# A change to a kernel

A Trainium2 kernel in Tile. Each change is traced through the code before it is run; then its result is given, and at the end why.

## The inputs

From the reference program:

~~~python
D_MODEL = 2048
BATCH = 1
SEQ = 256
DEPTH = 2
N_MEM = 256
N_MIXERS = 2
N_DIFF_LAYERS = (DEPTH + 1) // 2
N_MLA_LAYERS = DEPTH // 2
ROPE_THETA = 500000.0
Q_BLOCK = 128
EPS = 1e-6
DA_HEAD_DIM = 128
DA_HEADS = D_MODEL // (2 * DA_HEAD_DIM)
DA_ROT = DA_HEAD_DIM // 4
MLA_NOPE = 128
MLA_ROPE = 64
MLA_V = 128
MLA_HEADS = D_MODEL // MLA_V
MLA_Q_LORA = D_MODEL // 4
MLA_KV_LORA = D_MODEL // 4
CA_HEADS = 4
CA_HEAD_DIM = 128
D_FF = 4 * D_MODEL
kernel_name = "hybrid_diffattn_mla_memxattn_sqrelu"
_drawn_inputs = setup_inputs
def setup_inputs(seed: int = 0) -> dict:
    key = jax.random.key(seed)
    ks = jax.random.split(key, 22)
    D = D_MODEL
    return {
        "x": _normal(ks[0], (BATCH, SEQ, D), 1.0),
        "mem": _normal(ks[1], (BATCH, N_MEM, D), 1.0),
        "positions": jnp.broadcast_to(jnp.arange(SEQ, dtype=jnp.int32), (BATCH, SEQ)),
        "attn_norm": _gain(ks[2], (DEPTH, D)),
        "cross_norm": _gain(ks[3], (DEPTH, D)),
        "mlp_norm": _gain(ks[4], (DEPTH, D)),
        "mem_norm": _gain(ks[5], (D,)),
        "final_norm": _gain(ks[6], (D,)),
        "da_wqkv": _normal(ks[7], (N_DIFF_LAYERS, D, 3 * D), D ** -0.5),
        "da_lambda": _normal(ks[8], (N_DIFF_LAYERS, 4, DA_HEAD_DIM), 0.1),
        "da_subln": _gain(ks[9], (N_DIFF_LAYERS, 2 * DA_HEAD_DIM)),
        "da_wo": _normal(ks[10], (N_DIFF_LAYERS, D, D), D ** -0.5),
        "mla_wdown": _normal(ks[11], (N_MLA_LAYERS, D, MLA_Q_LORA + MLA_KV_LORA + MLA_ROPE), D ** -0.5),
        "mla_q_norm": _gain(ks[12], (N_MLA_LAYERS, MLA_Q_LORA)),
        "mla_kv_norm": _gain(ks[13], (N_MLA_LAYERS, MLA_KV_LORA)),
        "mla_wuq": _normal(ks[14], (N_MLA_LAYERS, MLA_Q_LORA, MLA_HEADS * (MLA_NOPE + MLA_ROPE)), MLA_Q_LORA ** -0.5),
        "mla_wukv": _normal(ks[15], (N_MLA_LAYERS, MLA_KV_LORA, MLA_HEADS * (MLA_NOPE + MLA_V)), MLA_KV_LORA ** -0.5),
        "mla_wo": _normal(ks[16], (N_MLA_LAYERS, MLA_HEADS * MLA_V, D), (MLA_HEADS * MLA_V) ** -0.5),
        "ca_wq": _normal(ks[17], (DEPTH, D, CA_HEADS * CA_HEAD_DIM), D ** -0.5),
        "ca_wkv": _normal(ks[18], (DEPTH, D, 2 * CA_HEADS * CA_HEAD_DIM), D ** -0.5),
        "ca_wo": _normal(ks[19], (DEPTH, CA_HEADS * CA_HEAD_DIM, D), (CA_HEADS * CA_HEAD_DIM) ** -0.5),
        "mlp_wup": _normal(ks[20], (DEPTH, D, D_FF), D ** -0.5),
        "mlp_wdown": _normal(ks[21], (DEPTH, D_FF, D), D_FF ** -0.5),
    }
def setup_inputs(seed=0):
    import zlib
    import numpy as np
    out = dict(_drawn_inputs(seed))
    spreads = {}
    factors = {'cross_norm': 8.0,
     'mlp_norm': 2.703,
     'mem_norm': 8.0,
     'final_norm': 2.789,
     'da_subln': 3.83,
     'mla_q_norm': 8.0,
     'mla_kv_norm': 8.0}
    for name, (base, spread) in spreads.items():
        noise = np.random.default_rng([zlib.crc32(name.encode()), seed]).standard_normal(out[name].shape)
        drawn = base * np.exp(spread * noise) if base else spread * noise
        out[name] = __import__('jax').numpy.asarray(drawn.astype(out[name].dtype))
    for name, factor in factors.items():
        out[name] = (out[name] * factor).astype(out[name].dtype)
    return out
~~~

## The kernel

This version passes the check below. Parts that the changes do not touch are left out, as marked.

~~~python
import math
from contextlib import ExitStack, nullcontext
import numpy as np
import concourse.bass as bass
import concourse.tile as tile
from concourse import mybir
from concourse._compat import with_exitstack
F32 = mybir.dt.float32
F32R = mybir.dt.float32r
I32 = mybir.dt.int32
U16 = mybir.dt.uint16
AF = mybir.ActivationFunctionType
ALU = mybir.AluOpType
AX = mybir.AxisListType
P = 128
D = 2048
S = 256
NT = 2
CH = 512
EPS = 1e-6
WARM = 9
RAWS = 7
MLP_BLOCKS = 8
LAST = MLP_BLOCKS - 1
SEVEN = (1, 2, 3, 4, 5, 6, 7)
SPREAD = {("p1", 1), ("p5", 1), ("p6", 0), ("p6", 1), ("p2", 0), ("p2", 1), ("p7", 1)}
EVS = 7
WEAVE = "A1", "A2", "A5", "A3", "A6 B1", "A7 B2", "A4", "B5", "B3", "B6", "B7", "B4"
# ... lines 29 to 35 stand in the diff
LAMBDA_INIT = 0.8 - 0.6 * math.exp(-0.3 * 0)
SC_DA = 1.0 / math.sqrt(128)
SC_MLA = 1.0 / math.sqrt(192)
SC_CA = 1.0 / math.sqrt(128)
DA_ROT, MLA_ROPE = 32, 64
NF = DA_ROT // 2 + MLA_ROPE // 2
G_ATTN, G_CROSS, G_MLP, G_MEM, G_Q, G_KV, G_SUB, NG = 0, 32, 64, 96, 112, 116, 120, 122
C_ID, C_MASK, C_FREQ, NC_ = 0, 128, 256, 256 + NF
@with_exitstack
def trunk(ctx, tc, x, xT, xT0, mem, memT, positions, gcols, gfinal, lam_vecs, consts, W, out):
    nc = tc.nc
    def pool(name, bufs, space=None):
        kw = {"space": space} if space else {}
        return ctx.enter_context(tc.tile_pool(name=name, bufs=bufs, **kw))
    keep = pool("keep", 1)
    wraw = pool("wraw", RAWS)
    whalf = pool("whalf", 4)
    units = pool("units", 12)
    work = pool("work", 2)
    small = pool("small", 3)
    banks = pool("banks", 8, bass.MemoryType.PSUM)
    turned = pool("turned", 6, bass.MemoryType.DRAM)
    serial = [0]
    def nm(s):
        serial[0] += 1
        return f"{s}_{serial[0]}"
    def unit():
        return units.tile([P, 2, 4, S], F32R, tag="unit", name=nm("unit"))
    def bank(tag="ax"):
        return banks.tile([P, CH], F32, tag="bank", name=nm(tag))
    clock = [0.0]
    side = []
    free_banks = [4]
    class Task:
        def __init__(self, gen):
            self.gen = gen
            self.done = False
            self.waits = None
            self.ready = clock[0]
            self.serial = serial[0]
            side.append(self)
            self.step()
        def step(self):
            try:
                d = next(self.gen)
            except StopIteration:
                self.done = True
                side.remove(self)
                return
            if isinstance(d, Task):
                self.waits = d
            else:
                self.waits = None
                self.ready = clock[0] + d
        def due(self):
            if self.waits is not None:
                if not self.waits.done:
                    return math.inf
                self.waits = None
                self.ready = clock[0]
            return self.ready
    def pump():
        while True:
            now = [t for t in side if t.due() <= clock[0]]
            if not now:
                return
            min(now, key=lambda t: (t.ready, t.serial)).step()
    def need(tasks):
        for task in tasks:
            while not task.done:
                nxt = min(side, key=lambda t: (t.due(), t.serial))
                clock[0] = max(clock[0], nxt.due())
                nxt.step()
    class Held:
        def __init__(self, tile=None):
            self.held = tile
            self.tasks = []
            self.part = None
        @property
        def tile(self):
# ... lines 116 to 374 left out
    def sum_squares(acc, src, scale=1.0):
        junk = work.tile([P, CH], mybir.dt.bfloat16, tag="junk", name=nm("junk"), bufs=1)
        return nc.scalar.activation(junk[:, : src.shape[1]], src, AF.Square, scale=scale, accum_out=acc)
    def rsqrt_mean(ss, n, count, extra=None):
        r = small.tile([P, 4], F32, tag="rs", name=nm("rs"))
        nc.vector.tensor_scalar(r[:, :n], ss, 1.0 / count, EPS, ALU.mult, ALU.add)
        nc.gpsimd.tensor_tensor(r[:, :n], r[:, :n], mhalf.broadcast_to([P, n]), ALU.pow)
        return r
    def row_norm(ss, count):
        tot = small.tile([P, 1], F32, tag="tot", name=nm("tot"))
        nc.vector.tensor_reduce(tot, ss, AX.X, ALU.add)
        return rsqrt_mean(tot, 1, count)
    def times(r, c, keep_name):
        o = small.tile([P, 1], F32, tag="times", name=nm(keep_name))
        nc.vector.tensor_scalar(o, r, c, None, ALU.mult)
        return o
    class Stream:
        def __init__(self, gcol, sent=None):
            self.gcol = gcol
            self.sent = sent
            self.units = {}
            self.ss = [small.tile([P, 4], F32, tag="ss", name=nm("ss"), bufs=6) for _ in range(NT)]
        def feed(self, c, t, ps):
            if c not in self.units:
                self.units[c] = Held(unit())
            xc = xs[t][:, c * CH : (c + 1) * CH]
            def task():
                sum_squares(self.ss[t][:, c : c + 1], xc)
                yield T_ADD
                pt = transpose4(xc, ps)
                split(self.units[c], t, scaled(pt, g[:, self.gcol + 4 * c : self.gcol + 4 * c + 4]))
                yield T_TURN
            def unscaled():
                if c in self.sent:
                    with urgent():
                        there = half_words(xc)
                    yield self.sent[c]
                    pt = turned_by_dma(there)
                    yield T_SENT + T_BACK - self.sent[c]
                else:
                    yield T_ADD
                    pt = transpose4(xc, ps)
                with behind(c == 2 and casts[-7]):
                    split(self.units[c], t, pt)
                sum_squares(self.ss[t][:, c : c + 1], xc)
                yield T_TURN
            self.units[c].run(task() if self.sent is None else unscaled())
        def norms(self):
            self.rstd = [row_norm(self.ss[t], D)[:, 0:1] for t in range(NT)]
        def scales(self, scale, tag):
            need([self.normed])
            return keep2(self.rstd, scale, tag)
        def done(self):
            def task():
                for c in range(4):
                    for i in self.units[c].tasks:
                        yield i
                self.norms()
                yield 0.0
            if self.sent is None:
                self.norms()
            else:
                self.normed = Task(task())
            return [self.units[c] for c in range(4)]
    class Forms(Stream):
        def __init__(self, gcol):
            super().__init__(gcol)
            self.turning = {}
            self.raw = [raw_tile().rearrange("p (k t) -> p k t", t=P) for _ in range(NT)]
            self.forms = {}
        def form(self, key):
            if key not in self.forms:
                self.forms[key] = Held(unit().rearrange("p a k (h t) -> p a (k h) t", t=P))
            return self.forms[key]
        def halves(self, key, x, src):
            f = self.form(key)
            hi = f[:, 0, 4 * x : 4 * x + 4]
            nc.scalar.copy(hi, src)
            nc.vector.tensor_tensor(f[:, 1, 4 * x : 4 * x + 4], src, f32(hi), ALU.subtract)
        def feed(self, c, t, ps):
            xc = xs[t][:, c * CH : (c + 1) * CH]
            def task():
                if c in UP_SENT:
                    with urgent():
                        there = half_words(xc)
                    yield T_SENT
                    pt = turned_by_dma(there)
                    yield T_BACK
                else:
                    if c == 3:
                        sum_squares(self.ss[t][:, c : c + 1], xc)
                    yield T_ADD
                    pt = transpose4(xc, ps)
                rows = self.raw[t][:, 4 * c : 4 * c + 4]
                cols = g[:, self.gcol + 4 * c : self.gcol + 4 * c + 4]
                with urgent() if c in UP_SENT else nullcontext():
                    with behind(c in UP_SENT and summed[UP_SENT[c][t]]):
                        nc.vector.tensor_tensor(rows, pt, cols.unsqueeze(2).broadcast_to([P, 4, P]), ALU.mult)
                    self.halves((t, c // 2), c % 2, rows)
                if c < 3:
                    sum_squares(self.ss[t][:, c : c + 1], xc)
                yield T_TURN
            form = self.form((t, c // 2)).run(task())
            self.turning[t, c] = form.tasks[-1]
        def sum_of(self, key, inputs):
            for task in inputs:
                yield task
            for x in range(2):
                a11, a12, a21, a22 = (self.raw[t][:, 8 * h + 4 * x : 8 * h + 4 * x + 4] for t in range(NT) for h in range(2))
                o, p, q, op = {
                    "s1": (a22, a21, a22, ALU.subtract), "s2": (a22, a22, a11, ALU.subtract),
                    "s4": (a12, a12, a22, ALU.add), "s3": (a21, a11, a21, ALU.subtract),
                }[key]
                nc.vector.tensor_tensor(o, p, q, op)
                self.halves(key, x, o)
                yield T_SUM
        def done(self):
            self.rstd = [row_norm(self.ss[t], D)[:, 0:1] for t in range(NT)]
            inputs = [k for t in range(NT) for h in range(2) for k in self.forms[t, h].tasks]
            for key in ("s1", "s2", "s4", "s3"):
                task = Task(self.sum_of(key, inputs))
                self.form(key).tasks.append(task)
                inputs = [task]
            return self
        def unit_of(self, u):
            return FormUnit(self, u)
    class FormUnit:
        def __init__(self, forms, u):
            self.tiles = [forms.form((t, u // 2)) for t in range(NT)]
            self.at = 4 * (u % 2)
            self.tasks = [forms.turning[t, u] for t in range(NT)]
        def get(self, half, kk, t):
            return self.tiles[t][:, half, self.at + kk]
    summed = {}
    def add_residual(t, c, ps):
        xc = xs[t][:, c * CH : (c + 1) * CH]
        summed[c, t] = nc.vector.tensor_tensor(xc, xc, ps, ALU.add)
    def evacuate(ps, scale):
        e = work.tile([P, CH], F32, tag="ev", name=nm("ev"), bufs=EVS)
        nc.scalar.activation(e[:, : ps.shape[1]], ps, AF.Copy, scale=scale)
        return e
    def rope(view, cos, sin, heads, half):
        a, b = view[:, :, 0:half], view[:, :, half : 2 * half]
        c = cos.unsqueeze(1).broadcast_to([P, heads, half])
        s = sin.unsqueeze(1).broadcast_to([P, heads, half])
        m = [work.tile([P, heads, half], F32, tag=f"rope{i}", name=nm("rope"), padded_shape=[P, 4, 32], bufs=1) for i in range(2)]
        n = [work.tile([P, heads, half], F32, tag=f"rope{i + 2}", name=nm("rope"), padded_shape=[P, 4, 32], bufs=1) for i in range(2)]
        e = nc.gpsimd
        e.tensor_tensor(m[0], a, c, ALU.mult)
        e.tensor_tensor(m[1], b, s, ALU.mult)
        e.tensor_tensor(n[0], b, c, ALU.mult)
        e.tensor_tensor(n[1], a, s, ALU.mult)
        e.tensor_tensor(a, m[0], m[1], ALU.subtract)
        e.tensor_tensor(b, n[0], n[1], ALU.add)
    def heads_T(ps, t, scale, dst, rot=None, spare=False, given=None, by_dma=False):
        def task():
            while given and not given():
                yield 0.5
            e = evacuate(ps, scale() if given else scale)
            if rot:
                cos, sin, heads, half = rot
                rope(e.rearrange("p (h d) -> p h d", h=heads), cos, sin, heads, half)
            if by_dma:
                yield T_ROT + (14.0 if given else -3.0) if rot else 0.2
                there = half_words(e)
                yield T_SHORT
                landed = turned_by_dma(there)
                yield T_LAND
                split(dst, t, landed)
                yield T_TURN
                return
            yield T_ROT if rot else T_EV
            b = ps
            if spare:
                b = yield from side_bank()
            split(dst, t, transpose4(e, b))
            if spare:
                give_back()
            yield T_TURN
        dst.run(task())
    def values(ps, t, scale, dst):
        hi = dst[:, 0, 2 * t : 2 * t + 2, :].rearrange("p a b -> p (a b)")
        lo = dst[:, 1, 2 * t : 2 * t + 2, :].rearrange("p a b -> p (a b)")
# ... lines 558 to 682 left out
    def attend_diff(q, k, v, dst, coef, subcols, slack=0.0, sent=False):
# ... lines 684 to 694 left out
                    p0 = pr[:, 2 * i * nk : (2 * i + 1) * nk]
                    p1 = pr[:, (2 * i + 1) * nk : (2 * i + 2) * nk]
                    ai = a[:, i * nk : (i + 1) * nk]
                    nc.vector.tensor_scalar(ai, p1, rs[:, 2 * i + 1 : 2 * i + 2], None, ALU.mult)
                    nc.vector.scalar_tensor_tensor(ai, p0, rs[:, 2 * i : 2 * i + 1], ai, ALU.mult, ALU.add)
                planes = parted(a) if sent else None
            yield T_SM + 6.3 + slack
            if planes is not None:
                give_back()
                yield 2.0
                landed = turned_here(planes)
                yield T_JOIN
                pT = prob_T(joined(landed, planes), 2)
            else:
                pT = prob_T(a, 2, sb)
                give_back()
            yield T_TURN + 1.6
            if not out:
                out.append((yield from side_bank()))
            po = out[0]
            nb = nk // P
            for i, h in enumerate(heads):
                for kb in range(nb):
                    blk = slice((i * nb + kb) * P, (i * nb + kb + 1) * P)
                    mm3(
                        po[:, h * S : (h + 1) * S], pT[:, 0, blk], pT[:, 1, blk],
                        val(v, 0, kb, h * S, S), val(v, 1, kb, h * S, S), kb == 0, kb == nb - 1,
                    )
        def normed(t, blocks, out):
            for b in blocks:
                yield b
            po = out[0]
            ss = small.tile([P, 2], F32, tag="ss2", name=nm("ss2"))
            for h in range(2):
                sum_squares(ss[:, h : h + 1], po[:, h * S : (h + 1) * S])
            r = rsqrt_mean(ss, 2, S)
            os = work.tile([P, CH], F32, tag="ev", name=nm("os"), bufs=EVS)
            nc.vector.tensor_tensor(
                os.rearrange("p (h d) -> p h d", h=2), po.rearrange("p (h d) -> p h d", h=2),
                r[:, 0:2].unsqueeze(2).broadcast_to([P, 2, S]), ALU.mult,
            )
            if dst.part:
                yield T_NORM
                give_back()
                there = half_words(os)
                yield T_SHORT
                landed = turned_by_dma(there)
                yield T_LAND
                split(dst, t, scaled(landed, subcols, dst.part(t)))
                yield T_TURN
                return
            yield T_NORM + slack
            split(dst, t, scaled(transpose4(os, po), subcols))
            give_back()
            yield T_TURN
        def task():
            for i in q.tasks + k.tasks:
                yield i
            out = [[], []]
            b0 = Task(block(0, (0, 1), out[0]))
            yield 4.0
            b1 = Task(block(1, (0,), out[1]))
            n0 = Task(normed(0, [b0], out[0]))
            yield 4.0
            b2 = Task(block(1, (1,), out[1]))
            yield Task(normed(1, [b1, b2], out[1]))
            yield n0
        dst.run(task())
    def plan_k(name, n, width=CH, start=0):
        plan.extend((name, start + i, width) for i in range(n))
    def plan_rows(name, g):
        plan.extend((name, 4 * c + g, CH) for c in range(4))
    def plan_cross(l):
        plan.extend(lambda u=u: split_rows(W[f"ca_wq{l}"][u], G_CROSS + 16 * l + 4 * u) for u in range(4))
        plan_k(f"ca_wkv{l}", 4, start=4)
        plan_k(f"ca_wo{l}", 4)
    def plan_mlp(l):
        plan.extend(j for line in mlp_lines[l][:2] for item in line for j in item.jobs)
    class Chunk:
        def __init__(self, l, kind, halves, c=0, open=True, close=True):
# ... lines 775 to 781 stand in the diff
            return [Item(self, u, [job]) for u, job in enumerate(self.all)]
    class Item:
        def __init__(self, of, u, jobs):
            self.of, self.u, self.jobs = of, u, jobs
            self.early = None
    class Seven:
        kind = "seven"
        ORDER = "p1 p1 p5 p5 p6 p3 p6 p3 p2 p7 p2 p7 p4 p4".split()
        A = {"p1": (0, 0), "p2": (0, 1), "p3": "s4", "p4": (1, 1), "p5": "s1", "p6": "s2", "p7": "s3"}
        def __init__(self, l, b):
            self.l, self.b = l, b
            self.raw = {}
            self.banks = {}
        def fetch(self, i, j, x, onto=None, home=None):
            src = W[f"mlp_wup{self.l}"][4 * (2 * self.b + j) + 2 * i + x]
            if onto is not None:
                tc.keep_in_program_order(nc.gpsimd.dma_start(onto, src, accum_op=ALU.add))
                return onto
            raw = raw_tile() if home is None else home
            load(raw, src)
            return raw
        def job(self, p, x):
            def add(o, q):
                nc.vector.tensor_tensor(o, o, q, ALU.add)
            loads = {"p1": (("t", x), (0, 1)), "p6": ((22, x), (1, 1)), "p2": ((21, x), (1, 0))}
            def fetch():
                key, (i, j) = loads[p]
                if key not in self.raw:
                    home = f32(unit()).rearrange("p a k t -> p (a k t)") if p == "p1" and x == 0 and self.b < LAST - 2 else None
                    self.raw[key] = self.fetch(i, j, x, home=home)
            def run():
                r = self.raw
                if p in loads:
                    fetch()
                if p == "p1":
                    o = self.fetch(0, 0, x)
                    self.fetch(0, 0, x, r["t", x])
                elif p == "p5":
                    o = r["t", x]
                elif p == "p6":
                    o = r["t", x]
                    with behind(lows[-1]):
                        add(o, r[22, x])
                elif p == "p3":
                    o = r[22, x]
                    split = halves_of(o)
                    self.fetch(0, 1, x, o)
                    return split
                elif p == "p7":
                    o = r.pop((22, x))
                elif p == "p2":
                    o = r.pop((21, x))
                    with behind(lows[-1]):
                        add(r["t", x], o)
                else:
                    o = r.pop(("t", x))
                return halves_of(o)
            if p in loads:
                run.fetch = fetch
            return run
        def items(self):
            order = [(p, self.ORDER[:i].count(p)) for i, p in enumerate(self.ORDER)]
            return [Item(self, u, [self.job(*u)]) for u in order]
        def products(self, a, u, copied, out):
            p, x = u
            form = a.form(self.A[p])
            need(form.tasks)
            on = {"p6": "p1", "p7": "p1", "p4": "p1", "p3": "p5"}.get(p, p)
            if x == 0 and on == p:
                self.banks[p] = bank("pr")
            o = self.banks[on]
            for h, (hi, lo) in enumerate(take()):
                for k in range(2):
                    kk = 4 * x + 2 * h + k
                    wh, wl = (w[:, k * CH : (k + 1) * CH] for w in (hi, lo))
                    mmul(o, form[:, 0, kk], wh, kk == 0 and on == p, False, on != p)
                    mmul(o, form[:, 0, kk], wl, False, False, on != p)
                    mmul(o, form[:, 1, kk], wh, False, kk == 7, on != p)
                pump()
            if x == 0:
# ... lines 862 to 878 left out
    class Pair:
# ... lines 880 to 908 left out
        def job(self, p):
            def run():
# ... lines 911 to 913 left out
                assert all(i in self.steps for i in before)
# ... lines 915 to 945 left out
        def products(self, inputs, p, landed=None):
# ... lines 947 to 955 left out
            if p == "p4" and self.by_sides:
# ... lines 957 to 959 left out
                for side in range(2):
# ... lines 961 to 966 left out
                    xc = xs[row][:, col * CH + side * S : col * CH + (side + 1) * S]
                    with urgent():
                        added.append(nc.vector.tensor_tensor(xc, xc, o, op))
# ... lines 970 to 984 left out
            for t, j, op in self.ADDS[p]:
                c = self.cols[j]
                xc = xs[t][:, c * CH : (c + 1) * CH]
                with urgent(), behind(added and p == "p7" and added[-1]):
                    summed = nc.vector.tensor_tensor(xc, xc, o, op)
# ... lines 990 to 1162 left out
    def x_pieces(at, n):
        for t, c in [(t, c) for t in range(NT) for c in range(4)][at : at + n]:
            xc = xs[t][:, c * CH : (c + 1) * CH]
            load(xc, x[t * P : (t + 1) * P, c * CH : (c + 1) * CH])
            sum_squares(norm.ss[t][:, c : c + 1], xc)
    def first_norm():
        x_pieces(6, 2)
        norm.rstd = [row_norm(norm.ss[t], D)[:, 0:1] for t in range(NT)]
# ... lines 1171 to 1205 left out
    def mem_norm():
        for t in range(NT):
            ss = small.tile([P, 4], F32, tag="ss", name=nm("ss"), bufs=6)
            for c in range(4):
                mt = work.tile([P, CH], F32, tag="ev", name=nm("memrow"), padded_shape=[P, 4 * P], bufs=EVS)
                load(mt, mem[t * P : (t + 1) * P, c * CH : (c + 1) * CH])
                sum_squares(ss[:, c : c + 1], mt)
            r = row_norm(ss, D)
# ... lines 1214 to 1268 left out
                project_group(last, each=(lambda c: m.append(given_unit(memT, c, G_MEM))) if gi == 3 else None)
            if gi < 3:
                held = project(gi + 1)
            mid(gi)
            last = o
        mk = mem_keys(m)
        nxt = Stream(gcol, SENT)
        project_group(last, nxt)
        return nxt, m, mk
    def cross(l, norm, m, mk):
        a = norm.done()
        q = Held(unit())
        ps = matmul_chunk(a)
        rq = norm.scales(SC_CA, "rq")
        for t in range(NT):
            heads_T(ps[t], t, rq[t], q)
        o = Held(unit())
        mv = []
        attend4(
            lambda h, first: whole(q, mk, h, S), q.tasks + mk.tasks,
            lambda: mv[0] if mv else None, o, False,
        )
        mv.append(mem_values(m))
        return project_out([o], G_MLP + 16 * l)
    def mlp(l, norm, gnext):
        a = norm.done()
        rstd = keep2(norm.rstd, 1.0, "r1")
        hid = {}
        chunk = {}
        sums = {}
        copied = {}
        turning = {}
        def out(b, c, t, src, r, wait):
            if (b, c) not in hid:
                hid[b, c] = Held(unit())
            dst = hid[b, c]
            def task():
                nc.scalar.activation(r, src, AF.Relu, scale=rstd[t])
                nc.scalar.activation(r, r, AF.Square)
                if b < LAST and (b, c) != (0, 1):
                    mine = [half_words(r), None]
                    if b == 0:
                        yield T_STORE
                        mine[1] = turned_by_dma(mine[0])
                        yield T_LAND - 5.0
                        split_landed(dst, t, mine[1])
                        yield T_DMA
                        return
                    if (c, t) == (0, 1):
                        yield T_BATCH + (10.0 if b == LAST - 1 else 0.0)
                        for other in turning.pop(b):
                            other[1] = turned_by_dma(other[0])
                        yield T_STORE - T_BATCH
                        mine[1] = turned_by_dma(mine[0])
                    else:
                        turning.setdefault(b, []).append(mine)
                        while mine[1] is None:
                            yield 0.7
                    yield T_LAND
                    split_landed(dst, t, mine[1])
                    yield T_DMA
                    return
                yield wait
                pt = yield from side_bank()
                pt = transpose4(r, pt)
                if b < LAST or (t, c) != (1, 0):
                    split(dst, t, pt)
                if b == LAST:
                    pair.keep(t, c, pt)
                yield T_TURN
                give_back()
            dst.run(task())
        def finish_chunk(of, ps, landed):
            for t in range(NT):
                if of.kind == "up":
                    r = work.tile([P, CH], F32, tag="ev", name=nm("ev"), bufs=EVS)
                    out(*of.halves[0], t, ps[t], r, T_SQ)
                else:
                    add_residual(t, of.c, ps[t])
                    if landed:
# ... lines 1349 to 1355 stand in the diff
                of = item.of
                if item.early:
                    item.early(hid)
                if isinstance(of, Seven):
                    of.products(
                        a, item.u, copied,
                        lambda t, c, src, r, b=of.b: out(b, c, t, src, r, T_SQ + 7.0),
                    )
                    continue
                if isinstance(of, Pair):
                    of.products([hid[LAST, c] for c in range(2)], item.u, landed)
                    continue
                n = len(of.all)
                if item.u == 0:
                    if of.open:
                        sums[of.kind, of.c] = [bank("mm") for _ in range(NT)]
                    chunk["acts"] = acts_of(of)
                act = chunk["acts"][item.u]
                need(act.tasks)
                for h, (hi, lo) in enumerate(take()):
                    for t in range(NT):
                        unit_part(sums[of.kind, of.c][t], act, h, hi, lo, t, of.open and item.u == 0, of.close and item.u == n - 1)
                if item.u == n - 1 and of.close:
                    finish_chunk(of, sums.pop((of.kind, of.c)), landed)
        line, end, pair = mlp_lines[l]
        limit = free_banks[0] - 1
        free_banks[0] -= limit
        run(line)
        def last(nxt):
            left = {(c, t): 1 for c in range(4) for t in range(NT)}
            for item in end:
                if isinstance(item.of, Pair):
                    for t, j, _ in Pair.ADDS[item.u]:
                        left[item.of.cols[j], t] += 1
            def landed(c, t, ps, alone, side=None):
                if side == 0:
                    assert left[c, t] == 1
                    nxt(c, t, ps, side)
                    return
                left[c, t] -= 1
                if not left[c, t]:
                    assert alone
                    nxt(*((c, t, ps) if side is None else (c, t, ps, side)))
            run(end, landed)
            assert not any(left.values())
            free_banks[0] += limit
        if gnext is None:
            return last
        nxt = Stream(gnext)
        last(nxt.feed)
        return nxt
    da_scales = []
    hooks[1] = lambda: load(const, consts)
    hooks[2] = positions_and_lambda
    hooks[3] = lambda: x_pieces(1, 1)
    hooks[4] = lambda: x_pieces(2, 2)
    hooks[5] = lambda: (x_pieces(4, 2), tables())
    hooks[6] = first_norm
    hd = DA_ROT // 2
    def project_diff(gi):
        q, k = Held(), Held()
        for i, dst in enumerate((q, k)):
            ps = matmul_chunk(acts, by_k=gi == i == 0)
            for t in range(NT):
                heads_T(
                    ps[t], t, (lambda i=i, t=t: da_scales[i][t]) if gi == 0 else da_scales[i][t], dst, (cos[:, t, :hd], sin[:, t, :hd], 4, hd),
                    spare=gi == 3, given=(lambda: da_scales) if gi == 0 else None, by_dma=gi < 2 or (gi, i) == (2, 0),
                )
        ps = matmul_chunk(acts)
        v = unit()
        for t in range(NT):
            values(ps[t], t, da_scales[1][t], v)
        return q, k, v
    da_slacks = [0.0, 0.0, 2.0, 1.2]
    norm, m, mk = attention(
        project_diff,
        lambda h, o: attend_diff(*h, o, coef, gsub, da_slacks.pop(0), len(da_slacks) == 3),
        lambda gi: mem_norm() if gi == 1 else None,
        G_CROSS, da_pairs,
    )
# ... lines 1436 to 1448 left out
    def latent(es, gcol, sent=False):
# ... lines 1450 to 1466 left out
        for t in range(NT):
            ss = small.tile([P, 1], F32, tag="ssl", name=nm("ssl"))
            with urgent():
                sum_squares(ss, es[t])
                rs.append(rsqrt_mean(ss, 1, CH)[:, 0:1])
# ... lines 1472 to 1595 left out
    ss = [small.tile([P, 4], F32, tag="ss", name=nm("ss"), bufs=6) for _ in range(NT)]
# ... lines 1597 to 1609 left out
    def finish(c, t, ps, side=None):
# ... lines 1611 to 1613 left out
        if side == 0:
            assert n == 3
            with urgent():
                s = small.tile([P, 1], F32, tag="tot", name=nm("left"))
                sum_squares(s, xs[t][:, of], 1.0 / math.sqrt(D))
# ... lines 1619 to 1621 left out
        with urgent():
            squared = sum_squares(ss[t][:, n : n + 1], xs[t][:, of], 1.0 / math.sqrt(D))
            if n == 2:
                nc.vector.tensor_reduce(part[t], ss[t][:, :3], AX.X, ALU.add)
# ... lines 1626 to 1630 left out
        with urgent():
            r = small.tile([P, 1], F32, tag="times", name=nm("rf"))
            total = nc.vector.tensor_tensor(r, ss[t][:, 3:4], part[t], ALU.add)
# ... lines 1634 to 1656 left out
def _layout(i):
# ... lines 1658 to 1692 left out
    for l in range(2):
# ... lines 1694 to 1696 left out
        w[f"mlp_wup{l}"] = _pack(f["mlp_wup"][l])
# ... lines 1698 to 1717 left out
~~~

## The check

Each version is built for the chip and then run in the instruction-level simulator with its race detector on. The run must end, and the outputs must be finite and agree with the reference within bounds. A version can fail by a data race, a semaphore race, a deadlock, NaN or inf, wrong values, a read of memory that it has not written, or a refusal by the build. The simulator fills memory that was never written with NaN and refuses most reads of bytes that still belong to an earlier tile. Tile gives a tile its slot at its first write; tiles of one tag take their slots in the order in which the code first writes them, while other ready work may be reordered; a deadlock over slots is found when the kernel is built. The race detector takes semaphore waits and drains, with what follows from them, as order. Queue order serves between TensorE's matmuls and transposes, except in the row-tile case below; on another engine it does not order a compute instruction's write after an earlier compute instruction's read, whatever the distance. It also counts as data races, when nothing orders them, two engines on one PSUM bank and 32-partition quadrant, reads included; two matmuls from different row tiles of one tiling mode into one bank and quadrant; and two Pool instructions in which different Q7 cores both read or both write the same 16 partitions, the cores being counted from each operand's start partition. A wait on an engine's compute instruction covers its earlier compute instructions. Most reads of SBUF or PSUM bytes last written under another tensor's name are refused, padding included.

## Change 1, to the kernel above

~~~diff
--- before.py
+++ after.py
@@ -29,7 +29,8 @@
 CLOSING = "u A1 u A2 B1 u A5 B2 u B5 u A6 u A3 B6 u B3 u A7 A4 u B7 u B4"
 T_EV, T_TURN, T_ROT, T_SM, T_SQ, T_ADD, T_NORM, T_SUM, T_BATCH, T_STORE, T_LAND, T_DMA, T_SHORT = 2.6, 2.6, 12.0, 6.5, 4.4, 2.2, 7.2, 3.0, 17.0, 22.0, 7.0, 8.0, 11.0
 URGENT = 250
-UP_SENT = {0: ((1, 1), (2, 0))}
+UP_ORDER = 0, 2, 3, 1
+UP_SENT = {0: ((1, 1), (2, 0)), 1: ((3, 0), (3, 1))}
 SENT = {0: 7.0, 1: 7.0, 2: 4.0}
 T_PART, T_JOIN, T_SENT, T_BACK, T_HOME = 5.0, 4.6, 7.0, 5.0, 3.5
 NEG = -1.0e30
@@ -775,7 +776,7 @@
             self.kind, self.halves, self.c, self.open, self.close = kind, halves, c, open, close
             if kind == "up":
                 ((b, h),) = halves
-                self.all = [(f"mlp_wup{l}", 4 * (2 * b + h) + u, CH) for u in range(4)]
+                self.all = [(f"mlp_wup{l}", 4 * (2 * b + h) + u, CH) for u in UP_ORDER]
             else:
                 self.all = [(f"mlp_wdown{l}", 8 * b + 2 * c + h, CH) for b, h in halves]
         def items(self):
@@ -1349,7 +1350,7 @@
                         landed(of.c, t, ps[t], True)
         def acts_of(of):
             if of.kind == "up":
-                return [a.unit_of(u) for u in range(4)]
+                return [a.unit_of(u) for u in UP_ORDER]
             return [hid[k] for k in of.halves]
         def run(line, landed=None):
             for item in line:
~~~

### Trace

1. Hunks in order.
 - Constants: adds `UP_ORDER = 0, 2, 3, 1` and key 1 in `UP_SENT`, with `((3, 0), (3, 1))`. This moves the `Forms.feed` tasks of c=1, t=0/1 onto the DRAM turning path (pool `turned`) and moves the write of `ss[t][:, 1:2]`.
 - `Chunk.__init__`: the four `mlp_wup` block indices of an up chunk now run 0, 2, 3, 1.
 - `acts_of`: the activation units run in the same order.

2. Do weights and activations still pair? For b=0, h=0 the jobs are blocks 0, 2, 3, 1 and the units are `unit_of(0), unit_of(2), unit_of(3), unit_of(1)`. `items` numbers by position, so trip 0 pairs block 0 with unit 0, trip 1 pairs block 2 with unit 2, and trip 3 pairs block 1 with unit 1. The start flag tests `item.u == 0` and the stop flag `item.u == n - 1`, both positions. An fp32 sum over k in another order stays within rounding. The pairing closes.

3. Is unit 1 readable at trip 3? `FormUnit.tasks` holds `forms.turning[t, 1]`, and `need(act.tasks)` runs those tasks first. `Seven.products` calls `need(form.tasks)`, and `sum_of` yields every input task. The forms themselves are guarded.

4. Is the lookup `summed[UP_SENT[c][t]]` valid for c=1? It asks for `summed[3, 0]` and `summed[3, 1]`, which `add_residual` stores. The task reaches the lookup 7.0 + 5.0 = 12.0 clock units after its feed. The loop of `project_out` is left out, so the spacing has to be estimated. One `ca_wo` chunk contracts 512 rows: 4 k-blocks x 3 products x 2 row tiles = 24 matmuls of N=512. At about 0.216 us each, as the Trainium skill's TensorE page gives for an isolated warm gap, that is about 5.2. The old entry agrees: c=0, t=1 names `(2, 0)`, two chunks later at +10.4, before +12. From c=1, chunk 3's sums likewise come at +10.4, so the lookup would find them.

5. Who else reads what the delayed task writes? The c=1 task now runs: half-words out, yield 7.0, `turned_by_dma`, yield 5.0, then the multiply, the halves, and only then `if c < 3: sum_squares(self.ss[t][:, c : c + 1], xc)`. Column 1 of `ss` is first written at +12. Before the change it was written after `yield T_ADD`, at +2.2.

6. When is `ss` read? `cross` returns the stream from `project_out`, and `mlp` begins with `a = norm.done()`. `Forms.done` opens with `self.rstd = [row_norm(self.ss[t], D)[:, 0:1] for t in range(NT)]`, and `row_norm` does `tensor_reduce(tot, ss, AX.X, ALU.add)` over all four columns. No `need` stands before it. `Stream.done` in its sent form yields each unit's tasks before calling `norms`, but `Forms` overrides that method. The `inputs` list in `Forms.done` guards only the sums that follow.

7. Trips, with chunk 0 fed at 0. Column 0 is due at 12, column 1 formerly at 5.2 + 2.2 = 7.4, and column 2 at 10.4 + 2.2 = 12.6. Chunk 3 is fed at about 15.6. Column 3 is written before its first yield by `if c == 3: sum_squares(...)`, a special case needed exactly because `done` follows without a wait. Now column 1 is due at 5.2 + 12 = 17.2, after 15.6. `feed` steps only its own new task, so feeding chunk 3 does not run the c=1 tasks.

8. Could Tile order the reduce behind the later square? Dependencies come from accesses as the code writes them. The square traced after the reduce becomes a write after a read, so it cannot supply the value. Column 1 is unwritten in this tile at the reduce.

9. What do those bytes hold? Tag `ss` has `bufs=6`. The first norm takes two tiles, `mem_norm` two, the cross stream two, and the `Forms` tiles come after those. Their slots are therefore reused and column 1 holds an earlier tile's bytes. The simulator refuses such a read, so the fault need not surface as NaN or as a wrong norm.

10. Remaining place: could the c=1 task instead run before chunk 3's add? That needs a spacing of 6 or more, against 5.2 by count, and would make the chunk-3 entries pointless. An extra wait inside the omitted `project_out` would also hide the fault. No printed line shows one, and the column-3 special case speaks against it.

11. Ranking: the reordered weights are consistent and the forms are guarded. The fault met first is `Forms.done` reducing `ss[t]` for both row tiles before the c=1 sum of squares is issued. The forecast is a read of bytes this tile has not written, still another tile's data.

Verdict before the run: it reads memory that it has not written, or goes out of bounds (chance of passing: 13 in 100).

### Result

The version read memory that it had not written, or went out of bounds.

~~~text
RuntimeError: Attempt to read data for sbuf tensor ss_901_4269 (id: 819) accessed memory that's potentially conflicting with
  - ss_4_113 (line 397, id: 19)
~~~

## Trying a fix

Steps 5 to 9 found this fault: `ss_901_4269` is the `Forms` tile reduced without column 1, and `ss_4_113`, allocated at line 397 in `Stream.__init__`, is the earlier tile in its slot. Sent chunks' squares must precede their first yield, requiring no wait in `Forms.done`.

~~~diff
--- before.py
+++ after.py
@@ -459,4 +459,5 @@
                     with urgent():
                         there = half_words(xc)
+                    sum_squares(self.ss[t][:, c : c + 1], xc)
                     yield T_SENT
                     pt = turned_by_dma(there)
@@ -473,5 +474,5 @@
                         nc.vector.tensor_tensor(rows, pt, cols.unsqueeze(2).broadcast_to([P, 4, P]), ALU.mult)
                     self.halves((t, c // 2), c % 2, rows)
-                if c < 3:
+                if c < 3 and c not in UP_SENT:
                     sum_squares(self.ss[t][:, c : c + 1], xc)
                 yield T_TURN
~~~

Columns 0 and 1 are now squared as their chunk is fed, like column 3; column 2 keeps its earlier time, before chunk 3. All four are therefore written before the reduce. The squares still read the summed residual, and tile counts stay the same. The failing version was already built, so a slot deadlock is unlikely. The remaining risk is a race in the new DRAM turn of chunk 1, or the lookup of `summed[3, t]`. Chance of passing: 85 in 100.

The patched version passed the check.

The run confirms the cure: the patched version passes the check; it was not run on a chip. Both parts of the change stay. "Sent chunks' squares must precede their first yield" goes too far: chunk 0's square, due at 12 by the estimate, already preceded chunk 3, and a wait in `Forms.done` was another possible repair. That the moved squares read the summed residual rests on the left-out loop of `project_out`, which must add before it feeds; column 3's square already relied on that. Column 2 still rests on spacing and could be summed before `yield T_ADD`.

## Why change 1 failed

The check refuses most reads of bytes last written under another tensor's name. That `Forms.done` reduces all four columns without a wait comes from the code. Before the change, column 1 was protected only by the short `T_ADD` = 2.2, which put its square ahead of chunk 3.

A chip (not run) would be harmed. The square traced after the reduce cannot feed it, so the norm would take an old value from the slot.

The trace in hindsight. The cause was reached. Steps 5 to 7 decided it, and they hold. The recounts hold too: 24 matmuls at 0.216 give about 5.2, and the c=1 sum falls at 5.2 + 12 = 17.2 against chunk 3 at about 15.6. Step 9's count of six earlier tiles before the `Forms` tiles agrees with the message.

The message prints no column. The code points to column 1, the one whose square the change delays; the patch moves column 0 as well, so the run does not single it out.

The spacing in steps 4, 7 and 10 was an estimate, because the `project_out` loop and the clock's advance are left out. The failure settles step 10's doubt about a hidden wait. It settles step 4's lookup only in part: the build had finished, so the lookup found an entry, but no printed line clears `summed`, and an entry left by an earlier `add_residual` would have served as well. The patched version keeps that lookup and the reordered blocks, and passes the check with both.

To carry over. When a delayed task gains a longer yield before a write, find every consumer that reads the result without waiting for that task, by `need` or by yielding it. Compare the new due time of the write with the moment the consumer is traced, column by column.
